# A change to a kernel

A Trainium2 kernel in Tile. Each change is traced through the code before it is run; then its result is given, and at the end why.

## The inputs

From the reference program:

~~~python
D_MODEL = 1024
BATCH = 1
SEQ = 1024
DEPTH = 1
CHUNK = 64
Q_BLOCK = 128
A_HEADS = 8
A_HEAD_DIM = 64
A_WIDTH = A_HEADS * A_HEAD_DIM
IDX_HEADS = 4
IDX_DIM = 64
TOPK_MAX = 256
REL_BUCKETS = 32
REL_MAX_DIST = 128
SSM_GROUPS = 16
SSM_GROUP_CH = 16
SSM_WIDTH = SSM_GROUPS * SSM_GROUP_CH
SSM_STATE = 64
DT_MIN = 0.001
DT_MAX = 0.1
MEM_TOKENS = 256
MEM_HEADS = 4
MEM_HEAD_DIM = 64
MEM_WIDTH = MEM_HEADS * MEM_HEAD_DIM
N_BRANCHES = 3
FFN_DIM = 2816
NORM_EPS = 1e-6
IN_SPLITS = (A_WIDTH, A_HEAD_DIM, A_HEAD_DIM, IDX_HEADS * IDX_DIM, IDX_DIM, IDX_HEADS,
             SSM_WIDTH, MEM_WIDTH, N_BRANCHES * D_MODEL)
W_IN_COLS = (A_WIDTH + 2 * A_HEAD_DIM + IDX_HEADS * IDX_DIM + IDX_DIM + IDX_HEADS
             + SSM_WIDTH + MEM_WIDTH + N_BRANCHES * D_MODEL)
kernel_name = 'hybrid_dsa_s5_memory_macaron_block'
~~~

The reference program's inputs, by name, type and shape:

~~~text
x: float32 [1, 1024, 1024]
mem: float32 [1, 256, 1024]
ffn1_norm: float32 [1, 1024]
ffn1_w_in: float32 [1, 1024, 5632]
ffn1_w_out: float32 [1, 2816, 1024]
mix_norm: float32 [1, 1024]
w_in: float32 [1, 1024, 4548]
a_q_gain: float32 [1, 64]
a_k_gain: float32 [1, 64]
rel_bias: float32 [32, 8]
w_o_a: float32 [1, 512, 1024]
ssm_lambda_re: float32 [1, 16, 64]
ssm_lambda_im: float32 [1, 16, 64]
ssm_log_dt: float32 [1, 16]
ssm_b_re: float32 [1, 16, 64, 16]
ssm_b_im: float32 [1, 16, 64, 16]
ssm_c_re: float32 [1, 16, 16, 64]
ssm_c_im: float32 [1, 16, 16, 64]
ssm_d: float32 [1, 256]
w_glu: float32 [1, 256, 2048]
mem_norm: float32 [1, 1024]
w_mem_kv: float32 [1, 1024, 512]
m_q_gain: float32 [1, 64]
m_k_gain: float32 [1, 64]
w_o_m: float32 [1, 256, 1024]
w_out: float32 [1, 1024, 1024]
ffn2_norm: float32 [1, 1024]
ffn2_w_in: float32 [1, 1024, 5632]
ffn2_w_out: float32 [1, 2816, 1024]
final_norm: float32 [1, 1024]
~~~

## The kernel

This version passes the check below. Parts that the changes do not touch are left out, as marked.

~~~python
from contextlib import ExitStack, contextmanager
import concourse.bass as bass
import concourse.tile as tile
from concourse import mybir
from concourse._compat import with_exitstack
F32 = mybir.dt.float32
F16 = mybir.dt.float16
BF = mybir.dt.bfloat16
I32 = mybir.dt.int32
AF = mybir.ActivationFunctionType
OP = mybir.AluOpType
AX = mybir.AxisListType
PSUM = bass.MemoryType.PSUM
DRAM = bass.MemoryType.DRAM
P = 128
S = 1024
D = 1024
ND = D // P
HT = 512
FFN = 2816
NF = FFN // P
EPS = 1e-6
SCALE_C = float(204 << 23)
INV_MUL = 2.0 ** 50
# ... lines 25 to 41 left out
def sp(ap):
    return ap.rearrange("p (a t) -> p a t", a=2)
class Engine:
    def __init__(self, model, name, engine):
        self.model, self.name, self.engine = model, name, engine
# ... lines 47 to 57 left out
    def __init__(self, nc):
        self.nc = nc
        self.t = {n: 0.0 for n in self.ENGINES}
        self.dma, self.end = 0.0, 0.0
        self.wrote, self.used, self.last, self.slots, self.ring, self.free = {}, {}, {}, {}, {}, set()
        for n in self.ENGINES:
            setattr(self, n, Engine(self, n, getattr(nc, n)))
    def tile(self, t, bufs):
        ring = self.slots.setdefault(t.tensor.slot_key(), [])
        ring.append(t.tensor.name)
        if len(ring) > bufs:
            self.ring[t.tensor.name] = self.last.get(ring[-bufs - 1], 0.0)
        return t
# ... lines 71 to 97 left out
        at = max([self.t[e]] + [self.ring.get(a.tensor.name, 0.0) for a in outs])
# ... lines 99 to 124 left out
    def __init__(self, model):
        self.model = model
        self.threads, self.ev, self.fired, self.stream = [], {}, [], None
# ... lines 128 to 130 left out
    def add(self, gen, prio):
        self.threads.append([prio, self.t, None, gen])
# ... lines 133 to 143 left out
        m.end = self.t
# ... lines 145 to 174 left out
class Seg:
    def __init__(self, parts, nk, cols, rows=None, mul=1.0, base=None, k0=0):
        self.parts, self.nk, self.cols, self.rows, self.mul, self.base, self.k0 = parts, nk, cols, rows, mul, base, k0
        self.n = nk * cols
    def ready(self, t):
        return self.rows is None or self.rows.n >= self.k0 + self.nk and t >= self.rows.at[self.k0 + self.nk - 1]
    def cuts(self):
        n, m = (self.n, S) if self.rows is None else (self.nk, max(1, S // 2 // self.cols))
        return [(c, min(n, c + m)) for c in range(0, n, m)]
    def of_rows(self, a):
# ... lines 185 to 191 stand in the diff
        for g in segs:
            self.steps += [(self.square, g, c0, c1) for c0, c1 in g.cuts()]
        self.mark["square"] = self.first = len(self.steps)
        for i, g in enumerate(segs):
            if g.rows is not None:
                self.steps.append((self.weigh, g))
            self.steps.append((self.scale, g))
            self.mark["scale", i] = len(self.steps)
            self.steps += [(self.split, g, c0, c1) for c0, c1 in g.cuts()]
            self.mark["split", i] = len(self.steps)
        self.last = len(self.steps)
    def load(self, _):
        kb, nc = self.kb, self.kb.nc
        self.f = nc.tile(kb.wst.tile([P, self.n], F32, name="wf", tag="wf"), 2)
        o = 0
        for g in self.segs:
            g.f = self.f[:, o:o + g.n]
            g.w = g.f.rearrange("p (k c) -> p k c", k=g.nk)
            g.o = o
            o += g.n
            for c0, src in g.parts:
                nc.sync.dma_start(g.w[:, :, c0:c0 + src.shape[1]], src.rearrange("(k p) c -> p k c", p=P))
    def square(self, g, c0, c1):
        kb, nc = self.kb, self.kb.nc
        if c0 == 0:
            g.ss = kb.small.tile([P, 3], F32, name="wss", tag="wss", bufs=8)
            g.nss = len(g.cuts()) if g.rows is None else 1
            if g.rows is not None:
                g.rq = kb.small.tile([P, g.nk], F32, name="wrq", tag="wrq", bufs=6)
        if g.rows is None:
            nc.scalar.activation(kb.junk(c1 - c0), g.f[:, c0:c1], AF.Square, accum_out=g.ss[:, c0 // S:c0 // S + 1])
            return
        for k in range(c0, c1):
            acc = g.rq[:, k:k + 1]
            if k % 2 and g.cols <= 256:
                nc.vector.scalar_tensor_tensor(kb.junk2(g.cols), g.w[:, k], 1.0, g.w[:, k], op0=OP.mult, op1=OP.mult,
                                               accum_out=acc)
            else:
                nc.scalar.activation(kb.junk(g.cols), g.w[:, k], AF.Square, accum_out=acc)
    def weigh(self, g):
        kb, nc = self.kb, self.kb.nc
        j = kb.small.tile([P, g.nk], F32, name="wj", tag="wj", bufs=2)
        nc.vector.scalar_tensor_tensor(j, g.rq, 1.0, g.of_rows(g.rows.inv2), op0=OP.mult, op1=OP.mult,
                                       accum_out=g.ss[:, 0:1])
    def scale(self, g):
        kb, nc = self.kb, self.kb.nc
        t = kb.small.tile([P, 3], F32, name="wsc", tag="wsc", bufs=12)
        kb.cross_pow2(g.ss, g.nss, t)
        g.s, g.inv = t[:, 1:2], t[:, 2:3]
        if g.base is None:
            nc.vector.tensor_scalar(g.inv, t[:, 0:1], INV_MUL * g.mul, None, op0=OP.mult)
        else:
            nc.vector.tensor_scalar(g.inv, t[:, 0:1], INV_MUL * g.mul, g.base, op0=OP.mult, op1=OP.mult)
        if g.rows is not None:
            g.sc = kb.small.tile([P, g.nk], F32, name="wrs", tag="wrs", bufs=6)
            nc.vector.tensor_scalar(g.sc, g.of_rows(g.rows.inv), g.s, None, op0=OP.mult)
        self.inv = self.segs[0].inv
# ... lines 249 to 255 stand in the diff
        g.hl = hl.rearrange("p (j k c) -> p j k c", j=2, k=g.nk)
        if g.rows is None:
            nc.scalar.activation(h[:, c0:c1], g.f[:, c0:c1], AF.Copy, scale=g.s)
            nc.vector.scalar_tensor_tensor(l[:, c0:c1], g.f[:, c0:c1], g.s, h[:, c0:c1], op0=OP.mult, op1=OP.subtract)
        else:
            for k in range(c0, c1):
                nc.scalar.activation(g.hl[:, 0, k], g.w[:, k], AF.Copy, scale=g.sc[:, k:k + 1])
# ... lines 263 to 268 stand in the diff
                and (f != self.scale or t >= self.kb.due("ms")))
    def behind(self, m):
        v = m.t["vector"]
        return v if self.steps[self.stage][0] in (self.weigh, self.scale) else max(m.t["scalar"], v)
    def go(self, mark=None):
        upto = self.last if mark is None else self.mark[mark]
        while self.stage < upto:
            self.step()
    def step(self):
        m = self.kb.nc
        f, *a = self.steps[self.stage]
        end, m.end = m.end, 0.0
# ... lines 281 to 290 stand in the diff
            self.blocks.append(b)
    def begin(self, w, segs=None):
        i = self.pos[id(w)]
        if i > self.seen + 1:
            yield f"block{i - 1}"
        if i > self.seen:
# ... lines 297 to 306 stand in the diff
        for j in range(max(self.seen, 0), min(self.seen + 4, len(self.blocks))):
            b = self.blocks[j]
            if b.stage == 0:
# ... lines 310 to 341 stand in the diff
        nc.vector.scalar_tensor_tensor(hl[:, 1], src, t[:, 2:3], hl[:, 0], op0=OP.mult, op1=OP.subtract)
        self.n, self.at[k] = k + 1, nc.t["vector"] + 0.12
    def x(self, half):
        return lambda i, k: self.t[k][:, i, half * HT:(half + 1) * HT]
class Builder:
    def __init__(self, ctx, tc):
        self.ctx, self.tc, self.nc = ctx, tc, Model(tc.nc)
        en = ctx.enter_context
        self.const = en(tc.tile_pool(name="const", bufs=1))
        self.small = en(tc.tile_pool(name="small", bufs=2))
        self.wst = en(tc.tile_pool(name="wst", bufs=2))
        self.whl = en(tc.tile_pool(name="whl", bufs=3))
        self.tmp = en(tc.tile_pool(name="tmp", bufs=2))
        self.ps, self.rings = None, {}
# ... lines 356 to 361 stand in the diff
        self.ones_b = self.const.tile([P, P], BF, name="ones_b")
        nc.vector.memset(self.ones_b, 1.0)
        io = self.t2("io").bitcast(I32)[:, 0:P]
        nc.gpsimd.iota(io, pattern=[[1, P]], base=0, channel_multiplier=-1)
        self.ident = self.const.tile([P, P], F32, name="ident")
# ... lines 367 to 369 left out
        self.ident_h = self.const.tile([P, P], F16, name="ident_h")
        nc.vector.tensor_copy(self.ident_h, self.ident)
        nc.scalar.activation(self.junk(1), self.ones[:, 0:1], AF.Square)
    def junk(self, n):
        return self.small.tile([P, S], F16, name="junk", tag="junk", bufs=1)[:, 0:n]
    def junk2(self, n):
        return self.small.tile([P, 256], F16, name="junk2", tag="junk2", bufs=1)[:, 0:n]
    @contextmanager
    def psum(self, name, mm, ms, lg=0, ao=0):
        with self.tc.tile_pool(name=name, bufs=1, space=PSUM) as self.ps:
            self.n_ps = {"mm": mm, "ms": ms, "lg": lg, "ao": ao}
            yield self.ps
    def bank(self, tag, dt=F32):
        n = self.n_ps[tag]
        t = self.nc.tile(self.ps.tile([P, 2048 // mybir.dt.size(dt)], dt, name=tag, tag=tag, bufs=n), n)
        self.rings[tag] = t.tensor.slot_key()
        return t
    def due(self, tag):
        ring, n = self.nc.slots.get(self.rings.get(tag), []), self.n_ps[tag]
        return self.nc.last.get(ring[-n], 0.0) if len(ring) >= n else 0.0
    def mm(self):
        return self.bank("mm")
    def ms(self):
        return self.bank("ms")
    def t2(self, name):
        return self.nc.tile(self.tmp.tile([P, HT], F32, name=name, tag="t2", bufs=4), 4)
# ... lines 396 to 406 left out
        for _ in range(3):
# ... lines 408 to 432 left out
    def mul(self, o, a, b):
# ... lines 434 to 442 left out
    def load_gains(self, gains):
        nc = self.nc
        n = len(gains)
        rows = self.small.tile([n * ND, P], F32, name="grow", bufs=1)
        for i, g in enumerate(gains):
            nc.scalar.dma_start(rows[i * ND:(i + 1) * ND], g.rearrange("o (k p) -> (o k) p", p=P))
        yield None
        pt = self.ms()
        nc.tensor.transpose(pt[:, 0:n * ND], rows, self.ident[:n * ND, :n * ND])
        self.gcol = self.const.tile([P, n, ND], F32, name="gcol")
# ... lines 453 to 459 stand in the diff
        a = self.small.tile([P, n], F32, name="gsa", bufs=1)
        s = self.small.tile([P, n], F32, name="gsb", bufs=1)
        self.pow2(pt[:, 0:n], a, s)
        nc.vector.tensor_scalar(self.ginv, a, INV_MUL, None, op0=OP.mult)
        self.gs = self.const.tile([P, n, ND], F32, name="gs")
        for i in range(n):
            nc.vector.tensor_scalar(self.gs[:, i], self.gcol[:, i], s[:, i:i + 1], None, op0=OP.mult)
# ... lines 467 to 484 left out
    def load_x(self, xs, xd, xt, v, gains, norm):
        nc = self.nc
        first = self.stream.blocks[0]
# ... lines 488 to 500 left out
            turn(0, k, ("lg", "mm", "ms")[k % 3], act if k % 2 else nc.vector.tensor_copy)
# ... lines 502 to 518 left out
            turn(1, k, "ms", act if k % 3 == 2 else nc.vector.tensor_copy)
# ... lines 520 to 522 left out
    def rstd_row(self, v, n_out):
        nc = self.nc
        n = HT // P
        t = self.small.tile([P, n], F32, name="nv", tag="nv", bufs=2)
        y = self.small.tile([P, n], F32, name="ny", tag="ny", bufs=2)
        nc.vector.tensor_scalar(t, v, 1.0 / D, EPS, op0=OP.mult, op1=OP.add)
        self.rsqrt(y, t, "n")
        yield "dep"
        pr = self.bank("lg")
        for i in range(n):
            nc.tensor.transpose(pr[:, i * P:(i + 1) * P], y[:, i:i + 1].to_broadcast([P, P]), self.ident)
        n_out.append(pr)
        yield "dep"
    def row_sums(self, ss):
        pt = self.ms()
        n = HT // P
        for i in range(n):
            self.nc.tensor.matmul(pt[:, i:i + 1], ss[:, i * P:(i + 1) * P], self.ones[:, 0:1], start=True, stop=True)
        return pt[:, 0:n]
    def norm_split(self, xa, half, sums, gi, name, xs=None):
# ... lines 543 to 548 left out
        hs = {}
        for k in range(ND + 1):
            if k < ND:
                hs[k] = self.t2("hs")
                nc.vector.scalar_tensor_tensor(sp(hs[k]), xa[:, k, :, half] if xs is None else sp(xs[k]), self.gs[:, gi, k:k + 1], sp(r),
                                               op0=OP.mult, op1=OP.mult)
            if k:
                o = hv[:, k - 1, :, half * HT:(half + 1) * HT]
                nc.scalar.activation(o[:, 0], hs[k - 1], AF.Copy)
                (nc.vector if k % 2 else nc.gpsimd).tensor_tensor(o[:, 1], hs.pop(k - 1), o[:, 0], op=OP.subtract)
                if k == 2:
                    soon = nc.end
# ... lines 561 to 566 stand in the diff
            nc.scalar.activation(sp(ss), x, AF.Square)
        else:
            sq = self.t2("sq")
            nc.scalar.activation(sp(sq), x, AF.Square)
            nc.vector.tensor_tensor(ss, ss, sq, op=OP.add)
    def matmul3(self, out, w, x, nk, swap=False, ks=None):
        nc = self.nc
        for k in range(nk) if ks is None else ks:
            for i, (a, b) in enumerate(((0, 0), (1, 0), (0, 1)) if swap else ((0, 0), (0, 1), (1, 0))):
                nc.tensor.matmul(out, w(a, k), x(b, k), start=k == 0 and i == 0, stop=k == nk - 1 and i == 2)
# ... lines 577 to 579 left out
        return o + [(i, h) for i in range(2, n) for h in range(2)]
    @staticmethod
    def tail_order(n, m):
        o = [(i, h) for i in range(n - m) for h in range(2)]
        return o + [(i, h) for h in range(2) for i in range(n - m, n)]
    def ffn_blocks(self, w_in, w_out, gi, rows):
# ... lines 586 to 596 stand in the diff
        gt = {}
        for i, (f, half) in enumerate(self.head_order(NF)):
            if i in (0, 2):
                yield f"h{name}.{half}"
            w = a[f]
            yield from self.stream.begin(w)
            g, u = self.mm(), self.bank("lg")
            for j, out in ((0, g), (1, u)):
                for k0 in range(0, ND, 4):
# ... lines 606 to 612 left out
            rows.more()
            if half == 0:
                gt[f] = pool.tile([P, 2, HT], F32, name="gt", tag="gt", bufs=2)
            si = self.t2("si")
            nc.scalar.activation(si, g, AF.Silu, scale=w.inv)
            nc.vector.scalar_tensor_tensor(gt[f][:, half], u, w.inv, si, op0=OP.mult, op1=OP.mult)
            if half == 1:
# ... lines 620 to 625 stand in the diff
        order = [(d, half, slice(0, HT)) for d, half in self.tail_order(ND, m)]
        d, half, _ = order.pop()
        order += [(d, half, slice(c0, c1)) for c0, c1 in zip(cut, cut[1:])]
        def x_in(i):
            if i < len(order) and order[i][:2] not in xo:
                t = xo[order[i][:2]] = new_xo()
                nc.scalar.dma_start(t, xd_in[order[i][:2]])
        def begun(d, half, s):
            w = blocks[d // per]
            c = (d % per) * P
            yield from self.stream.begin(w, 1)
            acc, x, t = self.mm()[:, s], rows.x(half), xo[d, half][:, s]
# ... lines 638 to 644 stand in the diff
                yield None
            nc.vector.scalar_tensor_tensor(t, acc, g.inv, t, op0=OP.mult, op1=OP.add)
        def ended(n, more):
            d, half, s = order[n]
            w = blocks[d // per]
            c = (d % per) * P
            rows.flush()
            yield from self.stream.begin(w)
            end, x, t = self.bank("lg")[:, s], rows.x(half), xo[d, half][:, s]
            g1 = w.segs[1]
# ... lines 655 to 668 left out
    def keep_x(self, name, xa, ss, xd_out):
        nc = self.nc
        def done(d, half, _, acc, w, xo):
# ... lines 672 to 699 left out
        up = pool.tile([P, 8, 256], F32, name="rup")
        nc.sync.dma_start(up, bass.AP(tensor=br.tensor, offset=br.offset, ap=[[1, P], [384, 8], [1, 256]]))
# ... lines 702 to 710 left out
    def cross_pow2(self, ss, n, t):
        nc = self.nc
        pt = self.ms()
        top = ss.bitcast(BF).rearrange("p (n h) -> p n h", h=2)[:, :, 1]
        for i in range(n):
            nc.tensor.matmul(pt[:, 0:1], self.ones_b, top[:, i:i + 1], start=i == 0, stop=i == n - 1)
        self.pow2(pt[:, 0:1], t[:, 0:1], t[:, 1:2])
    def key_parts(self, pool, k, n, out, scale=None):
# ... lines 719 to 742 left out
        wt = [pool.tile([P, ND, 256], F32, name="mw"), t.rearrange("p i d -> p (i d)").rearrange("p (k c) -> p k c", k=ND)]
        nc.gpsimd.dma_start(wt[0], w[:, 0:256].rearrange("(k p) c -> p k c", p=P))
        ss = self.small.tile([P, 2], F32, name="mss", bufs=1)
# ... lines 746 to 802 left out
        rows, ldt, d_t = tile_("rows", [16, P]), tile_("ldt", [8, 2]), tile_("d", [16, 16])
# ... lines 804 to 824 left out
        rows, ldt, bs, cs_in, d_t = self.s5_in
# ... lines 826 to 863 left out
        nc.scalar.activation(cth, th, AF.Sin, scale=0.5)
# ... lines 865 to 877 left out
        den, a1, f0, f1, u = s8("den"), s8("a1"), s8("f0"), s8("f1"), s8("u")
# ... lines 879 to 941 left out
        u2 = s8("u2")
# ... lines 943 to 1006 left out
    def tok_unit(self, w, n, tok, step=4):
# ... lines 1008 to 1011 left out
        for k0 in range(0, ND, step):
# ... lines 1013 to 1022 left out
        for k0 in range(0, ND, 2):
# ... lines 1024 to 1031 left out
        for half in range(2):
# ... lines 1033 to 1065 left out
        sc = self.small.tile([P, 3], F32, name="ksc", bufs=1)
# ... lines 1067 to 1109 left out
        thr, low, d, u, acc = tile_("thr", I32), tile_("low", I32), tile_("d", I32), tile_("u"), tile_("acc")
# ... lines 1111 to 1296 left out
        for half in range(2):
# ... lines 1298 to 1316 left out
        for half in range(2):
# ... lines 1318 to 1348 left out
        for k0 in range(0, len(cols), 4):
# ... lines 1350 to 1362 left out
        on = self.t2("on")[:, 0:nh * 64].rearrange("p (h d) -> p h d", h=nh)
# ... lines 1364 to 1382 left out
        st = {}
# ... lines 1384 to 1418 left out
        def out(t):
            self.out_turn(st.pop(t), qT[:, t])
# ... lines 1421 to 1430 left out
        st, zs, done, todo = {}, {}, [], []
# ... lines 1432 to 1506 left out
        def out(i):
            if "oh" in st:
                b, oh = st.pop("oh")
                self.out_turn(oh, qT[:, b])
# ... lines 1511 to 1514 left out
    def in_turn(self, n, logits, exps, turn, mix, out, need=None):
        t = self.nc.t
        end, turned, mixed = {}, {}, {}
# ... lines 1518 to 1538 left out
    def mixer_blocks(self, w_in, w_glu, w_o_a, w_o_m, w_out, gi):
        base = self.ginv[:, gi:gi + 1]
# ... lines 1541 to 1545 left out
        w["go"] = [WBlock(self, [Seg([(0, w_glu[:, 256 * i:256 * (i + 1)]), (256, w_glu[:, D + 256 * i:D + 256 * (i + 1)])],
                                     2, HT, w["y"], mul=0.25),
                                 Seg([(0, w_o_m[:, 256 * i:256 * (i + 1)])], 2, 256, base=self.mvs[:, 2:3]),
                                 Seg([(0, w_o_a[:, 256 * i:256 * (i + 1)])], 4, 256, base=self.vs[:, 2:3])], 4)
                   for i in range(4)]
        w["g12"] = [WBlock(self, [Seg([(P * j, w_in[:, 1476 + D * (j + 1) + P * i:1476 + D * (j + 1) + P * (i + 1)])
                                       for j in range(2)], ND, 2 * P, mul=0.5, base=base)], 4)
                    for i in range(ND)]
# ... lines 1554 to 1560 stand in the diff
        mx = self.mx = en.enter_context(tc.tile_pool(name="mx", bufs=1))
        qS = mx.tile([P, 8, 8, P], F16, name="qS")
        kS = mx.tile([P, 2, S], F16, name="kS")
        v = mx.tile([P, 8, 64], F32, name="v")
        qmS = mx.tile([P, 8, 4, P], F16, name="qmS")
        self.masks, self.wk = {}, {b: mx.tile([P, P * (b + 1)], F32, name=f"wk{b}") for b in range(2, 8)}
        self.pick, self.rank = mx.tile([P, S], F16, name="pick"), mx.tile([P, S], F16, name="rank")
        self.dump, self.masking = mx.tile([P, S], F16, name="dump"), False
# ... lines 1569 to 1579 left out
        def side():
            with tc.tile_pool(name="ix", bufs=1) as pool:
# ... lines 1582 to 1592 left out
            self.at = yx.enter_context(tc.tile_pool(name="at", bufs=1)).tile([P, 12 * HT], F32, name="at")
# ... lines 1594 to 1603 left out
        def gate(b, c, j, d):
# ... lines 1605 to 1620 left out
        for i, blocks in enumerate(TOPK_ACT):
# ... lines 1622 to 1626 left out
            yield from self.heads_main(w["qa"][j], hv, 4, f"qa{j}")
        yield from self.heads_main(w["qm"], hv, 4, "qm")
        yield "us"
        yield from self.s5_main(w["u"], hv)
        yield "gates"
# ... lines 1632 to 1639 stand in the diff
        def g_in(n):
            if n < 2 * ND:
                gates[n] = room(3 * (n % 3), 3)
                nc.gpsimd.dma_start(gates[n], gd[:, n // 2, n % 2].rearrange("j p t -> p j t"))
        self.stream.BACKLOG = 3
        g_in(0)
        g_in(1)
        late = []
        for n in range(2 * ND):
# ... lines 1649 to 1653 left out
            gb, ga = self.bank("lg"), self.mm()
# ... lines 1655 to 1681 left out
            def rest(d=d, half=half, wa=wa, po=po, ta=ta, sb=sb):
                m = mt[d][:, half]
                nc.scalar.activation(m, po, AF.Copy, scale=wa.inv)
                nc.vector.scalar_tensor_tensor(m, ta, 1.0, m, op0=OP.add, op1=OP.mult)
                nc.gpsimd.tensor_tensor(m, m, sb, op=OP.add)
                if half == 1:
                    w["m"].put(d, mt[d].rearrange("p h t -> p (h t)"))
            late.append(rest)
            yield None
        w["out"][0].go(("split", 0))
# ... lines 1692 to 1702 stand in the diff
        late, sums = [], {}
        def between():
            if late:
                turn(*late.pop())
        def turn(d, half, c, xn):
            n = (c.stop - c.start) // P
            t0 = (half * HT + c.start) // P
            pt = self.bank("lg")
# ... lines 1711 to 1733 left out
        def done(d, half, c, acc, w, xo):
# ... lines 1735 to 1742 left out
def tile_hybrid_block(ctx, tc, x, mem, ffn1_norm, ffn1_w_in, ffn1_w_out, mix_norm, w_in, a_q_gain, a_k_gain, rel_bias,
# ... lines 1744 to 1747 left out
    kb = Builder(ctx, tc)
    nc, const, sched, stream = kb.nc, kb.const, kb.sched, kb.stream
    ctx.enter_context(kb.psum("ps", 2, 3, 2, 1))
    xa = const.tile([P, ND, 2, 2, HT // 2], F32, name="xa")
    nc.free.add(xa.tensor.name)
    ss = [const.tile([P, HT], F32, name=f"ss{h}") for h in range(2)]
    xd = [kb.dram.tile([ND, 2, P, HT], F32, name=f"xd{i}") for i in range(3)]
    for n in ("vs", "mvs"):
        setattr(kb, n, const.tile([P, 3], F32, name=n))
    for n in ("kss", "vss"):
# ... lines 1758 to 1768 stand in the diff
    lp = ld.enter_context(tc.tile_pool(name="ld", bufs=1))
    xt = [lp.tile([P, D], F32, name="xt", tag="xt", bufs=S // P) for i in range(S // P)]
    x_in = lambda e, i: e.dma_start(xt[i], x[0, i * P:(i + 1) * P])
    gains = kb.load_gains([ffn1_norm, mix_norm, ffn2_norm, final_norm, mem_norm])
    next(gains)
    for i in range(4):
        x_in(nc.sync if i < 2 else nc.scalar, i)
    a1[0].go("load")
# ... lines 1777 to 1780 left out
    def setup():
# ... lines 1782 to 1784 left out
        norm = [kb.norm_split(xa, h, lambda h=h: v[h], 0, "1", xs[h]) for h in range(2)]
# ... lines 1786 to 1788 left out
        kb.gga, kb.ca = kb.head_gains(a_q_gain, a_k_gain, "ga")
        kb.ggm, kb.cm = kb.head_gains(m_q_gain, m_k_gain, "gm")
        with tc.tile_pool(name="si", bufs=1) as pool:
            kb.s5_load(pool, ssm_lambda_re[0], ssm_lambda_im[0], ssm_log_dt[0], ssm_b_re[0], ssm_b_im[0], ssm_c_re[0],
                       ssm_c_im[0], ssm_d[0])
            with tc.tile_pool(name="sv", bufs=1) as pool:
                yield from kb.mem_kv(pool, mem[0], w_mem_kv[0])
            with tc.tile_pool(name="su", bufs=1) as pool:
                yield from kb.bias_strip(rel_bias, pool)
            with tc.tile_pool(name="sw", bufs=1) as pool:
# ... lines 1799 to 1801 left out
    def before(f):
        if f == 12 and g1.pool is pa:
            yield "setup"
            g1.pool = st.enter_context(tc.tile_pool(name="g2", bufs=1))
    def main():
        yield from kb.ffn_in("1", pa, a1, g1, xa, before)
        for h in range(2):
            sched.add(kb.norm_split(xa, h, lambda h=h: kb.row_sums(ss[h]), 1, "2"), 0)
# ... lines 1810 to 1824 stand in the diff
    sched.run()
_INS = ["x", "mem", "ffn1_norm", "ffn1_w_in", "ffn1_w_out", "mix_norm", "w_in", "a_q_gain", "a_k_gain", "rel_bias",
        "w_o_a", "ssm_lambda_re", "ssm_lambda_im", "ssm_log_dt", "ssm_b_re", "ssm_b_im", "ssm_c_re", "ssm_c_im",
        "ssm_d", "w_glu", "mem_norm", "w_mem_kv", "m_q_gain", "m_k_gain", "w_o_m", "w_out", "ffn2_norm",
        "ffn2_w_in", "ffn2_w_out", "final_norm"]
_OUTS = [((1, S, D), "float32")]
def kernel(**inputs):
# ... lines 1832 to 1838 left out
    for name in _INS:
        a = _np.ascontiguousarray(inputs[name])
        arrays[f"in_{name}_dram"] = a
        args.append(nc.dram_tensor(f"in_{name}_dram", a.shape, _mybir.dt.from_np(a.dtype), kind="ExternalInput").ap())
    for i, (shape, dtype) in enumerate(_OUTS):
        dt = _mybir.dt.from_np(_np.dtype(dtype))
        args.append(nc.dram_tensor(f"out_{i}_dram", shape, dt, kind="ExternalOutput").ap())
# ... lines 1846 to 1850 left out
~~~

## The check

Each version is built for the chip and then run in the instruction-level simulator with its race detector on. The run must end, and the outputs must be finite and agree with the reference within bounds. A version can fail by a data race, a semaphore race, a deadlock, NaN or inf, wrong values, a read of memory that it has not written, or a refusal by the build. The simulator fills memory that was never written with NaN and refuses most reads of bytes that still belong to an earlier tile. Tile gives a tile its slot at its first write; tiles of one tag take their slots in the order in which the code first writes them, while other ready work may be reordered; a deadlock over slots is found when the kernel is built.

## Change 1, to the kernel above

~~~diff
--- before.py
+++ after.py
@@ -185,7 +185,7 @@
         return a[:, self.k0:self.k0 + self.nk]
 class WBlock:
     def __init__(self, kb, segs, uses):
-        self.kb, self.segs, self.uses = kb, segs, uses
+        self.kb, self.segs, self.uses, self.takes = kb, segs, uses, 1
         self.n = sum(g.n for g in segs)
         self.stage, self.at = 0, 0.0
         self.steps, self.mark = [(self.load, None)], {"load": 1}
@@ -249,7 +249,8 @@
     def split(self, g, c0, c1):
         kb, nc = self.kb, self.kb.nc
         if g is self.segs[0] and c0 == 0:
-            self.parts = nc.tile(kb.whl.tile([P, 2 * self.n], F16, name="wh", tag="wh"), 3)
+            self.parts = kb.stream.take(self, 2 * self.n)
+            self.takes -= 1
         n = g.n
         hl = self.parts[:, 2 * g.o:2 * g.o + 2 * n]
         h, l = hl[:, 0:n], hl[:, n:2 * n]
@@ -263,6 +264,9 @@
                 nc.vector.scalar_tensor_tensor(g.hl[:, 1, k], g.w[:, k], g.sc[:, k:k + 1], g.hl[:, 0, k],
                                                op0=OP.mult, op1=OP.subtract)
         self.hl = self.segs[0].hl
+    def taking(self):
+        f, *a = self.steps[self.stage]
+        return f == self.split and a[0] is self.segs[0] and a[1] == 0
     def can(self, t):
         f, g = self.steps[self.stage][:2]
         return (t >= self.at and (f not in (self.weigh, self.scale) or g.ready(t))
@@ -281,10 +285,103 @@
         f(*a)
         self.stage += 1
         self.at, m.end = m.end, max(end, m.end if f == self.split else 0.0)
+class Use:
+    def __init__(self, uses):
+        self.uses = uses
+class SBlock(WBlock):
+    HALF = ND // 2 * P
+    FORMS = {"A11": (0, 0), "A12": (0, 1), "S1": (0, 2), "S2": (0, 3), "A22": (1, 0), "S3": (1, 1), "S4": (1, 2)}
+    def __init__(self, kb, gate, up, base):
+        self.kb, self.src, self.base, self.takes = kb, (gate, up), base, 2
+        self.use, self.hl = [Use(1), Use(1)], [None, None]
+        self.stage, self.at, self.sums_at = 0, 0.0, 0.0
+        self.steps = [(self.load, None), (self.sums, 0), (self.square, 0), (self.square, 1), (self.sums, 1), (self.scale, 0)]
+        self.first = len(self.steps) - 1
+        self.mark = {"load": 1}
+        self.steps += [(self.split, 0, 0)]
+        self.mark["head"] = len(self.steps)
+        self.steps += [(self.split, 0, 1), (self.split, 1, 0), (self.split, 1, 1)]
+        self.last = len(self.steps)
+        self.prev = None
+    @property
+    def uses(self):
+        return sum(u.uses for u in self.use)
+    def load(self, _):
+        kb, nc = self.kb, self.kb.nc
+        self.f = nc.tile(kb.wst.tile([P, 4 * self.HALF], F32, name="wf", tag="wf"), 2)
+        for i, src in enumerate(self.src):
+            o = self.f[:, 2 * i * self.HALF:2 * (i + 1) * self.HALF]
+            nc.sync.dma_start(o.rearrange("p (k c) -> p k c", k=ND), src.rearrange("(k p) c -> p k c", p=P))
+    def a(self, i):
+        return self.f[:, i * self.HALF:(i + 1) * self.HALF]
+    def sums(self, i):
+        kb, nc = self.kb, self.kb.nc
+        H = self.HALF
+        if i == 0:
+            self.s = kb.sums.tile([P, 4 * H], F32, name="wsum", tag="wsum")
+        s1, s2, s3, s4 = (self.s[:, j * H:(j + 1) * H] for j in range(4))
+        add = lambda o, x, y, op: nc.gpsimd.tensor_tensor(o, x, y, op=op)
+        if i == 0:
+            add(s1, self.a(2), self.a(3), OP.add)
+            add(s2, s1, self.a(0), OP.subtract)
+        else:
+            add(s3, self.a(0), self.a(2), OP.subtract)
+            add(s4, self.a(1), s2, OP.subtract)
+    def square(self, i):
+        kb, nc = self.kb, self.kb.nc
+        if i == 0:
+            self.ss = kb.small.tile([P, 3], F32, name="wss", tag="wss", bufs=8)
+        n = 2 * self.HALF
+        nc.scalar.activation(kb.junk(n), self.f[:, i * n:(i + 1) * n], AF.Square, accum_out=self.ss[:, i:i + 1])
+    def scale(self, _):
+        kb, nc = self.kb, self.kb.nc
+        t = kb.small.tile([P, 3], F32, name="wsc", tag="wsc", bufs=12)
+        kb.cross_pow2(self.ss, 2, t)
+        self.sc, self.inv = t[:, 1:2], t[:, 2:3]
+        nc.vector.tensor_scalar(self.inv, t[:, 0:1], INV_MUL, self.base, op0=OP.mult, op1=OP.mult)
+    def split(self, i, j):
+        kb, nc = self.kb, self.kb.nc
+        H = self.HALF
+        n = (4, 3)[i] * H
+        if j == 0:
+            self.hl[i] = kb.stream.take(self.use[i], 2 * n).rearrange("p (j c) -> p j c", j=2)
+            self.takes -= 1
+        c0, src = (((0, self.f[:, 0:2 * H]), (2 * H, self.s[:, 0:2 * H])),
+                   ((0, self.a(3)), (H, self.s[:, 2 * H:4 * H])))[i][j]
+        h, l = (self.hl[i][:, q, c0:c0 + src.shape[1]] for q in range(2))
+        nc.scalar.activation(h, src, AF.Copy, scale=self.sc)
+        nc.vector.scalar_tensor_tensor(l, src, self.sc, h, op0=OP.mult, op1=OP.subtract)
+    def form(self, name):
+        i, j = self.FORMS[name]
+        return lambda q, k: self.hl[i][:, q, j * self.HALF + k * P:j * self.HALF + (k + 1) * P]
+    def taking(self):
+        f, *a = self.steps[self.stage]
+        return f == self.split and a[1] == 0
+    def can(self, t):
+        f, *a = self.steps[self.stage]
+        if f == self.sums and (self.kb.sums is None or self.prev is not None and self.prev.stage < self.prev.last):
+            return False
+        if f == self.split and a != [0, 0] and t < self.sums_at:
+            return False
+        return t >= self.at and (f != self.scale or t >= self.kb.due("ms"))
+    def behind(self, m):
+        f = self.steps[self.stage][0]
+        return m.t["gpsimd"] if f == self.sums else m.t["vector"] if f == self.scale else max(m.t["scalar"], m.t["vector"])
+    def step(self):
+        m = self.kb.nc
+        f, *a = self.steps[self.stage]
+        end, m.end = m.end, 0.0
+        f(*a)
+        self.stage += 1
+        if f == self.sums:
+            self.sums_at = m.end
+        else:
+            self.at = m.end
+        m.end = max(end, m.end if f == self.split else 0.0)
 class Stream:
     BACKLOG = 3.0
     def __init__(self, sched):
-        self.sched, self.blocks, self.seen, self.pos = sched, [], -1, {}
+        self.sched, self.blocks, self.seen, self.pos, self.ring = sched, [], -1, {}, []
     def add(self, blocks):
         for b in blocks:
             self.pos[id(b)] = len(self.blocks)
@@ -297,10 +394,17 @@
             assert i == self.seen + 1
             self.seen = i
             self.sched.ev[f"block{i}"] = self.sched.t
-        w.go(None if segs is None else ("split", segs - 1))
+        w.go(("split", segs - 1) if isinstance(segs, int) else segs)
     @staticmethod
     def end(w):
         w.uses -= 1
+    def room(self):
+        return len(self.ring) < 3 or self.ring[-3].uses == 0
+    def take(self, user, n):
+        assert self.room()
+        self.ring.append(user)
+        kb = self.kb
+        return kb.nc.tile(kb.whl.tile([P, n], F16, name="wh", tag="wh"), 3)
     def prep(self):
         m = self.sched.model
         t = self.sched.t
@@ -310,32 +414,35 @@
                 if j < 2 or self.blocks[j - 2].stage == self.blocks[j - 2].last:
                     b.step()
             while 0 < b.stage < b.last and b.can(t) and b.behind(m) < t + self.BACKLOG:
-                if b.stage == b.first + 1 and j > 2 and self.blocks[j - 3].uses:
+                if b.taking() and not (self.room() and (j == 0 or self.blocks[j - 1].takes == 0)):
                     break
                 b.step()
 class Rows:
-    def __init__(self, kb, nk, tag, pool=None):
-        self.kb, self.nk, self.tag, self.pool, self.t = kb, nk, tag, pool, {}
+    def __init__(self, kb, nk, tag, pool=None, slot=None):
+        self.kb, self.nk, self.tag, self.pool, self.t, self.slot = kb, nk, tag, pool, {}, slot or (lambda k: k)
         self.inv = kb.const.tile([P, nk], F32, name=tag + "i")
         self.inv2 = kb.const.tile([P, nk], F32, name=tag + "j")
         self.n, self.at, self.late = 0, {}, []
-    def put(self, k, src):
-        self.late += [self.steps(k, src)]
+    def put(self, k, src, mul=None):
+        self.late += [self.steps(k, src, mul)]
         self.more()
     def more(self):
         self.late = [g for g in self.late if next(g, 0) is None]
     def flush(self):
         while self.late:
             self.more()
-    def steps(self, k, src):
+    def steps(self, k, src, mul):
         kb, nc = self.kb, self.kb.nc
         t = kb.small.tile([P, 3], F32, name="rsc", tag="rsc", bufs=4)
-        hl = self.t[k] = self.pool.tile([P, 2, S], F16, name=self.tag, tag=f"{self.tag}{k}")
+        hl = self.t[k] = self.pool.tile([P, 2, S], F16, name=self.tag, tag=f"{self.tag}{self.slot(k)}")
         nc.scalar.activation(kb.junk(S), src, AF.Square, accum_out=t[:, 0:1])
         yield None
         kb.pow2(t[:, 0:1], t[:, 1:2], t[:, 2:3])
         inv = self.inv[:, k:k + 1]
-        nc.vector.tensor_scalar(inv, t[:, 1:2], INV_MUL, None, op0=OP.mult)
+        if mul is None:
+            nc.vector.tensor_scalar(inv, t[:, 1:2], INV_MUL, None, op0=OP.mult)
+        else:
+            nc.vector.tensor_scalar(inv, t[:, 1:2], INV_MUL, mul, op0=OP.mult, op1=OP.mult)
         nc.vector.tensor_tensor(self.inv2[:, k:k + 1], inv, inv, op=OP.mult)
         nc.scalar.activation(hl[:, 0], src, AF.Copy, scale=t[:, 2:3])
         yield None
@@ -356,6 +463,7 @@
         self.dram = en(tc.tile_pool(name="dram", bufs=1, space=DRAM))
         self.sched = Sched(self.nc)
         self.stream = self.sched.stream = Stream(self.sched)
+        self.stream.kb, self.sums = self, None
         nc = self.nc
         self.ones = self.const.tile([P, P], F32, name="ones")
         nc.vector.memset(self.ones, 1.0)
@@ -453,7 +561,7 @@
         nc.vector.tensor_copy(self.gcol, pt[:, 0:n * ND])
         ss = self.small.tile([P, n], F32, name="gss", bufs=1)
         for i in range(n):
-            nc.vector.scalar_tensor_tensor(self.junk2(ND), self.gcol[:, i], 1024.0, self.gcol[:, i], op0=OP.mult,
+            nc.vector.scalar_tensor_tensor(self.junk2(ND), self.gcol[:, i], 4096.0, self.gcol[:, i], op0=OP.mult,
                                            op1=OP.mult, accum_out=ss[:, i:i + 1])
         pt = self.ms()
         nc.tensor.matmul(pt[:, 0:n], self.ones, ss, start=True, stop=True)
@@ -561,6 +669,53 @@
                 if k == ND:
                     self.sched.ev[f"h{name}.{half}"] = soon
                 yield max(self.sched.t, nc.t["vector"] - 2.5) if half else None
+    def norm_forms(self, xa, half, sums, gi, name, F):
+        nc = self.nc
+        yield f"x{name}.{half}"
+        out = []
+        yield from self.rstd_row(sums(), out)
+        r = out[0]
+        h = lambda k, i: xa[:, k, :, i]
+        K = ND // 2
+        def norm(k):
+            nc.vector.scalar_tensor_tensor(h(k, half), h(k, half), self.gs[:, gi, k:k + 1], sp(r), op0=OP.mult, op1=OP.mult)
+        def parts(form, k, x, e):
+            o = F[form][:, k]
+            nc.scalar.activation(sp(o[:, 0]), x, AF.Copy)
+            e.tensor_tensor(sp(o[:, 1]), x, sp(o[:, 0]), op=OP.subtract)
+        def pace():
+            return max(self.sched.t, nc.t["vector"] - 2.5)
+        if half == 0:
+            for k in range(ND + 1):
+                if k < ND:
+                    norm(k)
+                if k:
+                    q = k - 1
+                    parts("B11" if q < K else "B21", q % K, h(q, 0), nc.vector if q % 2 else nc.gpsimd)
+                    yield None
+            self.sched.ev[f"h{name}.0"] = max(nc.t["vector"], nc.t["gpsimd"])
+            return
+        sub = lambda e, o, x, y: e.tensor_tensor(o, x, y, op=OP.subtract)
+        for k in range(K):
+            norm(k)
+            sub(nc.gpsimd, h(k, 0), h(k, 1), h(k, 0))
+            norm(k + K)
+            yield pace()
+        for k in range(K):
+            t2 = sp(self.t2("hs"))
+            sub(nc.vector, t2, h(k + K, 1), h(k, 0))
+            parts("T2", k, t2, nc.vector)
+            sub(nc.gpsimd, h(k + K, 0), h(k + K, 0), t2)
+            yield pace()
+        self.sched.ev[f"f{name}.T2"] = nc.t["vector"]
+        for form, src in (("T1", lambda k: h(k, 0)), ("T3", lambda k: h(k, 1)), ("T4", lambda k: h(k + K, 0)),
+                          ("B22", lambda k: h(k + K, 1))):
+            for k in range(K):
+                if form == "T3":
+                    sub(nc.gpsimd, h(k, 1), h(k + K, 1), h(k, 1))
+                parts(form, k, src(k), nc.vector)
+                yield pace()
+            self.sched.ev[f"f{name}.{form}"] = nc.t["vector"]
     def square_add(self, ss, x, first):
         nc = self.nc
         if first:
@@ -586,11 +741,24 @@
         a = [WBlock(self, [Seg([(0, w_in[:, f * P:(f + 1) * P]), (P, w_in[:, FFN + f * P:FFN + (f + 1) * P])], ND, 2 * P,
                                base=self.ginv[:, gi:gi + 1])], 2) for f in range(NF)]
         return a, [self.out_block(w_out[:, d * P:(d + 1) * P], rows, 2) for d in range(ND)]
-    def out_block(self, w, rows, uses):
+    def out_block(self, w, rows, uses, first=0):
         n = rows.nk - 2
-        cuts = ((0, n), (n, 2))
+        return self.rows_block(w, rows, uses, ((first, n - first), (n, 2)))
+    def rows_block(self, w, rows, uses, cuts):
         return WBlock(self, [Seg([(0, w[k0 * P:(k0 + nk) * P])], nk, w.shape[1], rows, mul=0.5, k0=k0)
                              for k0, nk in cuts], uses)
+    def sblocks(self, w_in, w_out, gi, rows, chunks):
+        a = [SBlock(self, w_in[:, f * P:(f + 1) * P], w_in[:, FFN + f * P:FFN + (f + 1) * P], self.ginv[:, gi:gi + 1])
+             for f in range(NF)]
+        for p, q in zip(a, a[1:]):
+            q.prev = p
+        cols = [w_out[:, 2 * d * P:2 * (d + 1) * P] for d in range(ND // 2)]
+        b = [[self.rows_block(w, rows, 4, [(r0, r1 - r0)]) for w in cols] for r0, r1 in chunks[:-1]]
+        b.append([self.out_block(w, rows, 4, chunks[-1][0]) for w in cols])
+        order = []
+        for (r0, r1), blocks in zip(chunks, b):
+            order += a[max(r0 + 1, 0) if r0 else 0:min(r1 + 1, NF)] + blocks
+        return a, b, order
     def ffn_in(self, name, pool, a, rows, xa, before=None):
         nc = self.nc
         hv = self.hview(xa)
@@ -620,6 +788,101 @@
                 rows.put(f, gt[f].rearrange("p h t -> p (h t)"))
                 rows.flush()
             yield None
+    def ffn_strassen(self, name, rows, a, b, F, ring, chunks, xd):
+        nc = self.nc
+        st = {}
+        def product(out, w, form, x, on):
+            for k in range(ND // 2):
+                for i, (p, q) in enumerate(((0, 0), (0, 1), (1, 0))):
+                    nc.tensor.matmul(out, w.form(form)(p, k), F[x][:, k, q], start=not on and k == 0 and i == 0,
+                                     stop=k == ND // 2 - 1 and i == 2, skip_group_check=True)
+        def head1(f):
+            w = a[f]
+            yield from self.stream.begin(w, "head")
+            s = st[f] = {}
+            s["b1"], s["a"] = self.mm(), ring()
+            product(s["b1"], w, "A11", "B11", False)
+            nc.scalar.activation(s["a"], s["b1"], AF.Copy)
+            yield None
+        def head2(f):
+            w, s = a[f], st[f]
+            product(s["b1"], w, "A12", "B21", True)
+            s["si"] = ring()
+            nc.scalar.activation(s["si"], s["b1"], AF.Silu, scale=w.inv)
+            yield None
+        def body(f, need=None, heads=True):
+            w, s = a[f], st[f]
+            w.go()
+            if need:
+                yield need.format("T2")
+            b2, b3 = self.bank("lg"), self.bank("ao")
+            product(b2, w, "S2", "T2", False)
+            u2, u3 = ring(), ring()
+            nc.vector.tensor_tensor(u2, b2, s["a"], op=OP.add)
+            yield need.format("T1") if need else None
+            product(b3, w, "S1", "T1", False)
+            yield None
+            if heads:
+                yield from head2(f)
+            w.use[0].uses -= 1
+            if need:
+                yield need.format("T3")
+            product(b2, w, "S3", "T3", True)
+            nc.vector.tensor_tensor(u3, b2, s["a"], op=OP.add)
+            rows.more()
+            yield need.format("T4") if need else None
+            b4 = self.bank("lg")
+            c22 = s["a"]
+            nc.vector.tensor_tensor(c22, b3, u3, op=OP.add)
+            product(b4, w, "A22", "T4", False)
+            nc.vector.tensor_tensor(u3, b4, u3, op=OP.add)
+            gt = st[f] = ring("gt")
+            nc.gpsimd.tensor_tensor(gt[:, 0:HT], u3, s["si"], op=OP.mult)
+            yield need.format("B22") if need else None
+            product(b3, w, "S4", "B22", True)
+            w.use[1].uses -= 1
+            nc.vector.tensor_tensor(u2, b3, u2, op=OP.add)
+            nc.scalar.activation(u2, u2, AF.Silu, scale=w.inv)
+            nc.gpsimd.tensor_tensor(gt[:, HT:2 * HT], c22, u2, op=OP.mult)
+            yield None
+        def put(f):
+            rows.put(f, st.pop(f), a[f].inv)
+            rows.flush()
+        def out(blocks, r0, r1):
+            xo = {}
+            def x_in(i):
+                if i < 2 * ND:
+                    xo[i] = ring("xo")
+                    nc.scalar.dma_start(xo[i], xd[i // 2, i % 2])
+            x_in(0)
+            for i in range(2 * ND):
+                x_in(i + 1)
+                w, c = blocks[i // 4], i // 2 % 2 * P
+                yield from self.stream.begin(w)
+                g, acc, x, t = w.segs[0], self.mm(), rows.x(i % 2), xo.pop(i)
+                for k0 in range(0, g.nk, 4):
+                    self.matmul3(acc, lambda j, k: g.hl[:, j, k, c:c + P], lambda j, k: x(j, r0 + k), g.nk,
+                                 ks=range(k0, min(k0 + 4, g.nk)))
+                    yield None
+                self.stream.end(w)
+                nc.vector.scalar_tensor_tensor(t, acc, g.inv, t, op0=OP.mult, op1=OP.add)
+                nc.sync.dma_start(xd[i // 2, i % 2], t)
+        yield f"h{name}.0"
+        for f in range(2):
+            yield from head1(f)
+        for f in range(2):
+            yield from head2(f)
+        for f in range(2):
+            yield from body(f, "f" + name + ".{}" if f == 0 else None, False)
+            put(f)
+        c = 0
+        for f in range(2, NF):
+            yield from head1(f)
+            yield from body(f)
+            if f == chunks[c][1] and c < len(chunks) - 1:
+                yield from out(b[c], *chunks[c])
+                c += 1
+            put(f)
     def out_stage(self, blocks, rows, new_xo, xd_in, per, m, done, first=1, cut=(0, HT), between=None):
         nc = self.nc
         xo = {}
@@ -638,7 +901,7 @@
             g = w.segs[0]
             cuts = [0, *range(2, g.nk, 2), g.nk]
             for k0, k1 in zip(cuts, cuts[1:]):
-                self.matmul3(acc, lambda i, k: g.hl[:, i, k, c:c + P], lambda i, k: x(i, k)[:, s], g.nk, ks=range(k0, k1))
+                self.matmul3(acc, lambda i, k: g.hl[:, i, k, c:c + P], lambda i, k: x(i, g.k0 + k)[:, s], g.nk, ks=range(k0, k1))
                 rows.more()
                 if k0 == 4 and between is not None:
                     between()
@@ -1554,7 +1817,7 @@
         w["out"] = [self.out_block(w_out[:, 256 * i:256 * (i + 1)], w["m"], 4) for i in range(4)]
         order = [w["qi"], w["kv"], w["qa"][0], w["g0"][0], w["qa"][1], w["g0"][1], w["qm"]] + w["g0"][2:] + [w["u"]]
         return w, order + w["g12"] + w["go"] + w["out"]
-    def mixer(self, w, xa, ss, xd_in, xd_out):
+    def mixer(self, w, xa, ss, xd_in, xd_out, after):
         nc, tc, sched = self.nc, self.tc, self.sched
         hv = self.hview(xa)
         en = ExitStack()
@@ -1632,8 +1895,8 @@
         yield "oa.1"
         nc.free.discard(xa.tensor.name)
         yx.close()
-        pool = en.enter_context(tc.tile_pool(name="m3", bufs=1))
-        w["m"].pool = pool
+        m3 = ExitStack()
+        w["m"].pool = m3.enter_context(tc.tile_pool(name="m3", bufs=1, side="right"))
         heads = lambda t, half: lambda i, k: t[:, 4 * half:4 * half + 4, 2 * k + i]
         gates, mt, xf = {}, {}, xa.rearrange("p k a h t -> p (k a h t)")
         room = lambda i, n: xf[:, i * HT:(i + n) * HT].rearrange("p (j t) -> p j t", j=n)
@@ -1692,11 +1955,13 @@
         late.pop()()
         self.stream.BACKLOG = 3
         nc.free.add(xa.tensor.name)
-        xo = iter([qS[:, i % 8].rearrange("p h t -> p (h t)").bitcast(F32) for i in range(2 * ND)])
+        en.close()
+        xo, F = after()
+        xo = iter([xo[i % 8] for i in range(2 * ND)])
         for h in range(2):
-            sched.add(self.norm_split(xa, h, lambda h=h: self.row_sums(ss[h]), 2, "3"), 0)
+            sched.add(self.norm_forms(xa, h, lambda h=h: self.row_sums(ss[h]), 2, "3", F), 0)
         yield from self.out_stage(w["out"], w["m"], lambda: next(xo), xd_in, 2, 4, self.keep_x("3", xa, ss, xd_out), 4)
-        en.close()
+        m3.close()
     def final(self, xa, ss, gb, out):
         nc = self.nc
         xt = xa.rearrange("p k a h t -> p (k a h t)").rearrange("p (i n) -> p i n", i=S // P)
@@ -1758,11 +2023,12 @@
         setattr(kb, n, const.tile([P, 8], F32, name=n))
     kb.wi = const.tile([P, 2, 8, 4], F32, name="wi")
     kb.ginv = const.tile([P, 5], F32, name="ginv")
-    g1, g2 = Rows(kb, NF, "G"), Rows(kb, NF, "H")
+    chunks = [(0, 8), (8, 15), (15, 22)]
+    g1, g2 = Rows(kb, NF, "G"), Rows(kb, NF, "H", slot=lambda k: k - max(r0 for r0, _ in chunks if r0 <= k))
     a1, b1 = kb.ffn_blocks(ffn1_w_in[0], ffn1_w_out[0], 0, g1)
-    a2, b2 = kb.ffn_blocks(ffn2_w_in[0], ffn2_w_out[0], 2, g2)
+    a2, b2, order2 = kb.sblocks(ffn2_w_in[0], ffn2_w_out[0], 2, g2, chunks)
     mw, order = kb.mixer_blocks(w_in[0], w_glu[0], w_o_a[0], w_o_m[0], w_out[0], 1)
-    stream.add(a1 + b1 + order + a2 + b2)
+    stream.add(a1 + b1 + order + order2)
     st, ld = ExitStack(), ExitStack()
     pa = st.enter_context(tc.tile_pool(name="g1", bufs=1))
     g1.pool = pa
@@ -1810,15 +2076,41 @@
         xo = lambda: pa.tile([P, 2, HT], F32, name="xo", tag="gt", bufs=2)[:, 0]
         yield from kb.out_stage(b1, g1, xo, xd[0], 1, 2, kb.keep_x("2", xa, ss, xd[1]))
         st.close()
-        yield from kb.mixer(mw, xa, ss, xd[1], xd[2])
-        with tc.tile_pool(name="g3", bufs=1) as pool:
-            g2.pool = pool
-            yield from kb.ffn_in("3", pool, a2, g2, xa)
-            gb = pool.tile([P, 2, HT], F32, name="gb", tag="gt", bufs=2).rearrange("p h t -> p (h t)")
+        with ExitStack() as en:
+            F = {}
+            def after():
+                pool = en.enter_context(tc.tile_pool(name="g3", bufs=1, reuse_waits="tile"))
+                kb.sums = pool
+                for n in ("B11", "B21", "T2", "T1", "T3", "T4", "B22"):
+                    F[n] = pool.tile([P, ND // 2, 2, HT], F16, name="F" + n)
+                return [F[n][:, k].rearrange("p j t -> p (j t)").bitcast(F32) for n in ("T3", "T4") for k in range(4)], F
+            yield from kb.mixer(mw, xa, ss, xd[1], xd[2], after)
+            nc.free.discard(xa.tensor.name)
+            pool = g2.pool = en.enter_context(tc.tile_pool(name="g4", bufs=1, reuse_waits="tile"))
+            tiles = xa.rearrange("p k a h t -> p (k a h t)").rearrange("p (i t) -> p i t", t=HT)
+            n = {"post": 0, "gt": 0, "xo": 0}
+            first = {}
+            def early(i):
+                if i not in first:
+                    first[i] = pool.tile([P, 2, HT], F32, name="early", tag=f"H{i}")
+                return first[i]
+            def ring(kind="post"):
+                n[kind] += 1
+                i = n[kind] - 1
+                if kind == "post" and i < 8:
+                    return early(4 + i // 2)[:, i % 2]
+                if kind == "gt" and i == 0:
+                    return early(3).rearrange("p j t -> p (j t)")
+                if kind == "gt":
+                    i = 8 + 2 * (i % 2)
+                    return tiles[:, i:i + 2].rearrange("p i t -> p (i t)")
+                return tiles[:, i % 8 if kind == "post" else 12 + i % 4]
+            yield from kb.ffn_strassen("3", g2, a2, b2, F, ring, chunks, xd[2])
+            gb = pool.tile([P, 2, HT], F32, name="gb", tag="H7").rearrange("p h t -> p (h t)")
             nc.scalar.dma_start(gb, final_norm.to_broadcast([P, D]))
             xo = lambda: kb.t2("xo")
             done, between = kb.final(xa, ss, gb, out[0])
-            yield from kb.out_stage(b2, g2, xo, xd[2], 1, 2, done, cut=(0, HT // 2, HT), between=between)
+            yield from kb.out_stage(b2[-1], g2, xo, xd[2], 2, 1, done, cut=(0, HT // 2, HT), between=between)
             between()
     sched.add(setup(), 1)
     sched.add(main(), 3)
~~~

### Trace

1. Hunks in order.
   - `WBlock` gains `takes`; `split` gets its `wh` tile through `stream.take`.
   - `SBlock` is new: tags `wf`, `wsum`, `wss`, `wsc`, two `wh` tiles per block.
   - `Stream` gains `ring`, `room`, `take`; `prep` tests `taking`.
   - `Rows` gains `slot` (tags H0 to H7) and `mul`.
   - The gain constant goes from 1024 to 4096.
   - `norm_forms` writes seven F tiles and alters `xa` in place.
   - `rows_block`, `out_block(first)` and `sblocks` set the blocks and their order.
   - `ffn_strassen` uses banks mm, lg, ao, and xa, H and xd[2].
   - `out_stage` reads `x(i, g.k0 + k)`.
   - The mixer puts m3 on the right, closes `en` earlier and takes its xo from F.
   - Main opens g3 and g4.

2. Is the product algebra right? With a(0..3) = A11, A12, A21, A22, `sums` gives S1=A21+A22, S2=S1-A11, S3=A11-A21, S4=A12-S2. The in-place steps give h(k,0)=B12-B11 (T1), t2=B22-T1 (T2), h(k+K,0)=B21-T2, and h(k,1)=B22-B12 (T3). In `body`, u2=P6+P1; b2 then holds P6+P7, so u3=P1+P6+P7. c22=P5+u3 is C22. `b4 + u3` is C21, because the stored T4 has the opposite sign to the usual one. b3 ends as P5+P3, so u2 is C12; b1 is C11. The rows of A are gate and up, so gt is up times silu(gate) in both halves.

3. Scales: the old code multiplied `u` by `w.inv`. Now `u3` and `c22` stay raw and `rows.put(f, st.pop(f), a[f].inv)` moves the factor into `Rows.inv`. The AP scalar is [P,1], as `base` was. `wsc` has 12 slots: for a[8], four b blocks and a[9..11] follow before `put(8)`, seven scales, so its slot is not retaken.

4. Raw gt is larger, and `put` squares it into `junk`, an F16 tile. Could that square exceed F16? It plausibly can; `pow2` is left out, so the magnitude is not settled. `junk` is written only and never read. The Trainium skill's ScalarE tables page has the accumulator add the fp32 results, so `t[:, 0:1]` stays finite. An infinity in a discarded scratch remains a residual doubt. The 4096 constant halves the normed values, leaving room for differences of several terms.

5. Does PSUM accumulation survive the early reads? `product(..., on=False)` starts only at k=0, i=0; the second call on the same bank never starts. b1 is read by ScalarE after P1, then P2 adds. The PSUM page allows a synchronised read in mid-group, and `first_mm` elsewhere clears only its own bank. Each bank is a whole [P,512] F32 tile, so no other group shares b1, b2 or b3. Tile orders the accesses to one bank.

6. Two lg banks: body takes b2 and b4. `norm_forms` holds r in lg until its last `norm(k)`. Body(0) yields on `f3.T2`, set after all norms were emitted, before it takes b2. No cycle results. ao has one bank, and b3 ends before the next body takes it.

7. The `wh` ring has three slots. First trips: out2, out3, a0u0, then a0u1 needs out2 at zero uses; the mixer has ended every out unit before `head1(0)`. a1u0 needs out3, also zero. In body(1), a1u1 needs a0u0, which `w.use[0].uses -= 1` zeroed in body(0). Middle: a[f+1]u0 needs a[f-1]u1, zero after body(f-1). At f=8 the ring goes a8u0, a8u1, b0.0 to b0.3; b0.3 needs b0.0, whose four units each call `end`. The assert holds, and order from `sblocks` is a[0:9], b0, a[9:16], b1, a[16:22], b2, matching the calls.

8. `wsum` has one slot. `can` keeps a block's sums behind its predecessor's splits, but `go` ignores `can`. Could a[1]'s head emit sums before a[0] finishes split (1,1)? If so, a1's sums would wait for a0's tile release; a0's remaining splits need only wf, wsum and a free wh, and a1's head reads only `self.f`. Nothing in a0's split waits on a1's sums, so this is delay, not a cycle. From f=2 on, body emits every split before the next head.

9. H slots: k=0..7 in slots 0..7; 8..14 in 0..6; 15..21 in 0..6. `put(8)` comes after `out(b[0], 0, 8)`, and `put(15)` after `out(b[1], 8, 15)`, so each old row has its last matmul emitted before its tag is reissued. The early tiles H3 to H7 serve f=0 and 1; row 3 is put later. gb takes H7, last read by b0. Matmul index `x(j, r0 + k)` matches g.k0; the last blocks have segments (15,5) and (20,2).

10. xa as scratch: post tiles 0..7, gt 8..11, xo 12..15, sixteen of 512 columns, equal to 8*2*2*256. The first xa write is gt of f=1, after body(0) waited for `B22`, set when every form has been emitted. Does half 1 overwrite h(k,0) before B11 is split from it? Half 1 waits for x3.1, which follows the remaining tail units of half 1, while half 0 needs about ten priority-0 turns. The scheduler's lines are left out; the gap is ample.

11. F as staging: T3 and T4 give eight [P,512] F32 views for xo. T3 parts come after x3.1, when all residual units are emitted; Tile orders the overwrite. xd[2] is stored by sync and re-read by scalar DMA; a DRAM pool tile is tracked.

12. Space: g3 is 7*8 KiB plus wsum 8 KiB, 64 KiB; g4 is 8*4 KiB. The sum of 96 KiB equals the old g3, 22*4+8. With m3 on the right, g3 plus m3 is also about 96. `wh` and `wf` keep their earlier maximum. GpSimd operands are all in SBUF; VectorE has at most one PSUM input. Whether hidden mixer lines use the dropped name `pool` cannot be seen.

13. The printed lines should hold together. The riskiest access is the wh/wsum reuse around the first two blocks, closed by `room` and by a0's splits needing nothing of a1. The scratch overflow of step 4 is the main remaining doubt. A pass is forecast.

Verdict before the run: it passes the check (chance of passing: 68 in 100).

### Result

The version passed the check. It also gave the right result on a Trainium2 chip.

## Why change 1 passed

A near version produced NaN or inf:

~~~text
NonfiniteError: FT3_15409 has 32334 nonfinite elements, 49.3377685546875%
~~~

From that version to this one:

~~~diff
--- before.py
+++ after.py
@@ -2090,7 +2090,16 @@
             tiles = xa.rearrange("p k a h t -> p (k a h t)").rearrange("p (i t) -> p i t", t=HT)
             n = {"post": 0, "gt": 0, "xo": 0}
+            first = {}
+            def early(i):
+                if i not in first:
+                    first[i] = pool.tile([P, 2, HT], F32, name="early", tag=f"H{i}")
+                return first[i]
             def ring(kind="post"):
                 n[kind] += 1
                 i = n[kind] - 1
+                if kind == "post" and i < 8:
+                    return early(4 + i // 2)[:, i % 2]
+                if kind == "gt" and i == 0:
+                    return early(3).rearrange("p j t -> p (j t)")
                 if kind == "gt":
                     i = 8 + 2 * (i % 2)
~~~

The weakest place is scratch in `xa` while `norm_forms` still reads it. `tiles` pairs up so that tiles 0 to 7 are `xa` rows k=0 to 3 and tile 8 lies in row 4. `head1(0)` waits only for `h3.0`, so the four writes of `a` and `si` for f=0 and 1 can be emitted before half 1 is finished with `xa`. Body 0's `u2` follows only `f3.T2`.

In this version the eight posts of f=0 and 1 go to `early(4 + i // 2)`, tags H4 to H7, and the first gt to `early(3)`. The first `xa` write is then the gt of f=1, after body 0 has waited through `B22`.

The near version lacks those lines: posts land in tiles 0 to 7, and gt 0 in tile 8 before the `B22` wait. 32334 is 49.3378% of 65536, the elements of one [128, 512] slice of the T3 tile. Likely its source row was scratch from `ring`, too large for F16; the message does not name the overwriting write. The rule comes from the code: an event that frees one reader does not cover later readers of the same bytes. Tile orders accesses as emitted, so an early write replaces the data.

The trace in hindsight. The forecast was right. Step 10 decided it: "The first xa write is gt of f=1, after body(0) waited for `B22`", which recounts correctly, with eight posts in H4 to H7 and gt 0 in H3. Step 13 nevertheless ranked the wh/wsum reuse as riskiest. One clause is too wide: step 8 says a1's head "reads only `self.f`", which holds for its split (0,0), while the `sums` steps that `go("head")` also runs read back `s1` and `s2` from `wsum`. No other step is stated falsely.

Steps resting on left-out lines or a guess: 4 (`pow2`, magnitudes), 7 (that a0u1 is taken before a1u0, although `go` does not test `taking`; the three-slot test holds in either order), 10 (scheduler pacing of half 0 against half 1), 11 (where `x3.1` is set), and in 12 the m3 size and the hidden mixer lines. The pass settles these for this build: no fatal overflow, no cycle through the single wsum slot, enough space. Step 8 did not test the order of the GpSimd queue; the build found no cycle there.

To carry over. When a change uses a live tile as scratch, map each scratch index to the bytes it covers and compare its first write with the last reader still to be emitted, not with the event that merely lets the consumer start.
